# A change to a kernel

A Trainium2 kernel in Tile. Each change is traced through the code before it is run; then its result is given, and at the end why.

## The inputs

From the reference program:

~~~python
D_MODEL = 2048
BATCH = 1
SEQ = 256
DEPTH = 1
MEM_LEN = 256
D_MIX = D_MODEL
POOL_WIDTH = D_MIX // 4
POOL_WINDOWS = (2, 4, 8, 16)
POOL_GROUPS = len(POOL_WINDOWS)
POOL_GROUP_DIM = POOL_WIDTH // POOL_GROUPS
MLA_V_DIM = 128
MLA_HEADS = (D_MIX // 2) // MLA_V_DIM
MLA_NOPE_DIM = 128
MLA_ROPE_DIM = 64
MLA_QK_DIM = MLA_NOPE_DIM + MLA_ROPE_DIM
Q_LORA_RANK = 512
KV_LORA_RANK = 256
X_HEADS = 4
X_WIDTH = D_MIX // 4
X_HEAD_DIM = X_WIDTH // X_HEADS
D_FF = 5632
CONV_WIDTH = 3
ROPE_THETA = 10000.0
NORM_EPS = 1e-6
Q_BLOCK = 128
IN_COLS = POOL_WIDTH + Q_LORA_RANK + KV_LORA_RANK + MLA_ROPE_DIM + X_WIDTH
IN_SPLITS = (
    POOL_WIDTH,
    POOL_WIDTH + Q_LORA_RANK,
    POOL_WIDTH + Q_LORA_RANK + KV_LORA_RANK,
    POOL_WIDTH + Q_LORA_RANK + KV_LORA_RANK + MLA_ROPE_DIM,
)
kernel_name = "hybrid_pool_mla_memxattn_convglu"
_drawn_inputs = setup_inputs
def setup_inputs(seed: int = 0) -> dict:
    key = jax.random.key(seed)
    ks = jax.random.split(key, 24)
    f32 = jnp.float32
    L = DEPTH
    def nrm(k, shape, scale):
        return jax.random.normal(k, shape, f32) * scale
    def gain(k, n):
        return 1.0 + 0.02 * jax.random.normal(k, (L, n), f32)
    return {
        "x": nrm(ks[0], (BATCH, SEQ, D_MODEL), 1.0),
        "mem": nrm(ks[1], (BATCH, MEM_LEN, D_MODEL), 1.0),
        "g_mix": gain(ks[2], D_MODEL),
        "w_in": nrm(ks[3], (L, D_MODEL, IN_COLS), D_MODEL ** -0.5),
        "g_q_lat": gain(ks[4], Q_LORA_RANK),
        "w_q_up": nrm(ks[5], (L, Q_LORA_RANK, MLA_HEADS * MLA_QK_DIM), Q_LORA_RANK ** -0.5),
        "g_kv_lat": gain(ks[6], KV_LORA_RANK),
        "w_kv_up": nrm(ks[7], (L, KV_LORA_RANK, MLA_HEADS * (MLA_NOPE_DIM + MLA_V_DIM)), KV_LORA_RANK ** -0.5),
        "g_q_mla": gain(ks[8], MLA_QK_DIM),
        "g_k_mla": gain(ks[9], MLA_QK_DIM),
        "w_pool": nrm(ks[10], (L, POOL_GROUPS, POOL_GROUP_DIM, POOL_GROUP_DIM), POOL_GROUP_DIM ** -0.5),
        "pool_scale": 1.0 + 0.1 * jax.random.normal(ks[11], (L, POOL_WIDTH), f32),
        "g_mem": gain(ks[12], D_MODEL),
        "w_mem_kv": nrm(ks[13], (L, D_MODEL, 2 * X_WIDTH), D_MODEL ** -0.5),
        "g_q_x": gain(ks[14], X_HEAD_DIM),
        "g_k_x": gain(ks[15], X_HEAD_DIM),
        "w_o": nrm(ks[16], (L, D_MIX, D_MODEL), D_MIX ** -0.5),
        "g_ffn": gain(ks[17], D_MODEL),
        "w_gate": nrm(ks[18], (L, D_MODEL, D_FF), D_MODEL ** -0.5),
        "w_up": nrm(ks[19], (L, D_MODEL, D_FF), D_MODEL ** -0.5),
        "conv_w": nrm(ks[20], (L, CONV_WIDTH, D_FF), CONV_WIDTH ** -0.5),
        "conv_b": nrm(ks[21], (L, D_FF), 0.01),
        "w_down": nrm(ks[22], (L, D_FF, D_MODEL), D_FF ** -0.5),
    }
def setup_inputs(seed=0):
    import zlib
    import numpy as np
    out = dict(_drawn_inputs(seed))
    spreads = {}
    factors = {'g_mix': 5.477,
     'g_q_lat': 8.0,
     'g_kv_lat': 8.0,
     'g_q_mla': 8.0,
     'g_k_mla': 8.0,
     'g_mem': 8.0,
     'g_q_x': 8.0,
     'g_k_x': 8.0,
     'g_ffn': 4.067,
     'conv_b': 26.708}
    for name, (base, spread) in spreads.items():
        noise = np.random.default_rng([zlib.crc32(name.encode()), seed]).standard_normal(out[name].shape)
        drawn = base * np.exp(spread * noise) if base else spread * noise
        out[name] = __import__('jax').numpy.asarray(drawn.astype(out[name].dtype))
    for name, factor in factors.items():
        out[name] = (out[name] * factor).astype(out[name].dtype)
    return out
~~~

## The kernel

This version passes the check below. Parts that the changes do not touch are left out, as marked.

~~~python
import math
from contextlib import ExitStack
import numpy as np
import concourse.bass as bass
import concourse.tile as tile
from concourse import mybir
from concourse._compat import with_exitstack
from concourse.masks import make_causal_mask, make_identity
F32 = mybir.dt.float32
F32R = mybir.dt.float32r
BF16 = mybir.dt.bfloat16
AF = mybir.ActivationFunctionType
ALU = mybir.AluOpType
AX = mybir.AxisListType
P = 128
T = 256
NT = 2
D = 2048
KD = D // P
H = 8
NOPE = 128
ROPE = 64
QK = NOPE + ROPE
QR = 512
KVR = 256
XH = 4
XD = 128
DFF = 5632
KF = DFF // P
M = 256
EPS = 1e-6
WINDOWS = (2, 4, 8, 16)
STG = 2048
HS = 1024
NN = 512
PAIRS = KF // 2
KIND = "pSSSsSSSSSsSSSSSSSSSpp"
ORDER = (0, 1, 15, 2, 3, 16, 4, 5, 21, 17, 6, 7, 18, 8, 9, 19, 10, 11, 20, 12, 13, 14)
AWAY = (15, 16, 17, 18, 19, 20)
SEVEN = tuple(j for j, k in zip(ORDER, KIND) if k != "p")
SUMMED = tuple((c, j) for c in range(2) for j, k in zip(ORDER, KIND) if k == "S")
VEC = [
    ("g_mix", KD), ("g_ffn", KD), ("g_q_lat", QR // P), ("g_kv_lat", KVR // P),
    ("gq_nope", 1), ("gk_nope", 1), ("g_q_x", 1), ("g_k_x", 1), ("pool_scale", 4),
    ("cw0", KF), ("cw1", KF), ("cw2", KF), ("conv_b", KF),
]
VOFF = {}
_o = 0
for _n, _w in VEC:
    VOFF[_n] = _o
    _o += _w
NVEC = _o
TAB = {"cos": (0, NT * 32), "sin": (64, NT * 32), "gq": (128, 64), "gk": (192, 64), "edge": (256, 64)}
NTAB = 320
@with_exitstack
def layer(ctx, tc, xT_d, xn_d, memT_d, vec_d, tab_d, w_z_d, w_mqkr_d, w_q_d, w_kv_d, w_mem_d, w_pool_d, w_o_d,
          w_g_d, w_u_d, w_dn_d, out_d):
    nc = tc.nc
    const = ctx.enter_context(tc.tile_pool(name="const", bufs=1))
    stage = ctx.enter_context(tc.tile_pool(name="stage", bufs=1))
    psm = ctx.enter_context(tc.tile_pool(name="psm", bufs=4, space=bass.MemoryType.PSUM))
    psa = ctx.enter_context(tc.tile_pool(name="psa", bufs=4, space=bass.MemoryType.PSUM))
    uid = [0]
    def nm(s):
        uid[0] += 1
        return f"{s}_{uid[0]}"
    def ps_main():
        return psm.tile([P, 512], F32, tag="m", name=nm("psm"))
    def ps_aux():
        return psa.tile([P, 512], F32, tag="a", name=nm("psa"))
    def load_w(src, n, cut=STG, kept=False):
        raw = stage.tile([P, STG], F32, tag="wr", name=nm("wr"), bufs=3)
        for c in range(0, n, cut):
            keep(nc.sync.dma_start(raw[:, c:min(n, c + cut)], src[:, c:min(n, c + cut)]), kept)
        return raw[:]
    def keep(ins, on=True):
        return tc.keep_in_program_order(ins) if on else ins
    def split_w(raw, o, n, cut=HS, kept=False, shift=0):
        hi = stage.tile([P, HS + 64], F32R, tag="wh", name=nm("wh"), bufs=4)[:, shift:shift + HS]
        lo = stage.tile([P, HS + 64], F32R, tag="wl", name=nm("wl"), bufs=4)[:, shift:shift + HS]
        for c in range(0, n, cut):
            e = min(n, c + cut)
            keep(nc.scalar.copy(hi[:, c:e], raw[:, o + c:o + e]), kept)
            keep(nc.vector.tensor_tensor(lo[:, c:e], raw[:, o + c:o + e], hi[:, c:e].bitcast(F32), op=ALU.subtract),
                 kept)
        return hi, lo
    def two(act, k):
        if callable(act):
            return act(k)[:, 0], act(k)[:, 1]
        return act[:, k, 0:T], act[:, k, T:2 * T]
    def rounds(act, k, low):
        m = act(k)
        h, l = (m[:, 0], m[:, 1]) if len(m.shape) == 3 else (m[:, 0:T], m[:, T:2 * T])
        return (h,) if low else (h, l)
    def gemm_t(ps, raw, o, act, ks, first=True, last=True, between=None):
        ks = list(ks)
        nk = HS // P
        cs = range(0, len(ks), nk)
        for c in cs:
            kc = ks[c:c + nk]
            parts = split_w(raw, o + c * P, len(kc) * P, shift=16 if c // nk % 2 else 48)
            lows = (False, True) if c // nk % 2 == 0 else (True, False)
            for low in lows:
                for i, k in enumerate(kc):
                    for a, m in enumerate(rounds(act, k, low)):
                        nc.tensor.matmul(ps, parts[low][:, i * P:(i + 1) * P], m,
                                         start=first and c + i + a == 0 and not low,
                                         stop=last and c == cs[-1] and i == len(kc) - 1 and low == lows[1],
                                         skip_group_check=True)
            if between is not None and c == 0:
                between()
    def gemm_z(ps, raw, act, between, low_first):
        nk = HS // P
        parts = [split_w(raw, c * HS, HS, shift=16 if c else 48) for c in range(KD // nk)]
        for low in ((True, False) if low_first else (False, True)):
            for k in range(KD):
                i = k % nk
                for a, m in enumerate(rounds(act, k, low)):
                    keep(nc.tensor.matmul(ps, parts[k // nk][low][:, i * P:(i + 1) * P], m,
                                          start=k + a == 0 and low == low_first,
                                          stop=k == KD - 1 and low != low_first, skip_group_check=True))
            if low == low_first:
                between()
    def gemm_pair(pss, raws, act, between=None):
        nk = HS // P
        for s, (ps, raw) in enumerate(zip(pss, raws)):
# ... lines 127 to 129 left out
            for low in ((False, True) if s == 0 else (True, False)):
                for k in range(KD):
                    i = k % nk
                    for a, m in enumerate(rounds(act, k, low)):
                        nc.tensor.matmul(ps, parts[k // nk][low][:, i * P:(i + 1) * P], m,
                                         start=k + a == 0 and low == (s == 1), stop=k == KD - 1 and low == (s == 0),
                                         skip_group_check=True)
    def gemm_n(pss, hi, lo, act, k0, first, last, kept=False, by_span=False):
        nk, n = hi.shape[1], hi.shape[2]
        nj = len(pss[0])
# ... lines 140 to 143 left out
        for i in range(nk):
            for tt, j in order:
# ... lines 146 to 149 left out
                keep(nc.tensor.matmul(ps, xh, lo[:, i, o], start=False, stop=last and i == nk - 1), kept)
    def split_act(dst, src, scale=None, kept=False):
        h, l = (dst[:, 0], dst[:, 1]) if len(dst.shape) == 3 else (dst[:, 0:T], dst[:, T:2 * T])
        if scale is None:
            nc.scalar.copy(h, src)
            nc.vector.tensor_tensor(l, src, h.bitcast(F32), op=ALU.subtract)
        else:
            keep(nc.scalar.activation(h, src, AF.Copy, scale=scale), kept)
            keep(nc.vector.scalar_tensor_tensor(l, src, scale, h.bitcast(F32), op0=ALU.mult, op1=ALU.subtract), kept)
    vec = const.tile([P, NVEC + KD], F32, name="vec")[:, :NVEC]
    def v(name, i=0):
        o = VOFF[name] + i
        return vec[:, o:o + 1]
    eps = const.tile([P, 1], F32, name="eps")
    nc.vector.memset(eps[:], EPS)
    def rsqrt_(dst, src, scale):
        nc.scalar.activation(dst, src, AF.Sqrt, bias=eps[:], scale=scale)
        nc.vector.reciprocal(dst, dst)
    big = ctx.enter_context(tc.tile_pool(name="big", bufs=1))
    mix = ExitStack()
    mp = mix.enter_context(tc.tile_pool(name="mix", bufs=1))
    identf = mp.tile([P, P], F32, name="identf")
    identb = mp.tile([P, P], BF16, name="identb")
    cmask = mp.tile([P, P], BF16, name="cmask")
    ones = mp.tile([P, P], F32, name="ones")
    nc.vector.memset(ones[:], 1.0)
    x0 = mp.tile([P, 64 + KD * T], F32, tag="x", name="x0")
    xT = x0[:, 64:].rearrange("p (k t) -> p k t", t=T)
    small = mp.tile([P, 192], F32, name="small")
    so = [0]
    def sm(n):
        o = so[0]
        so[0] += n
        return small[:, o:o + n]
    def tok():
        return mp.tile([P, 512], F32, tag="tok", name=nm("tok"), bufs=3)
    def s4():
        return mp.tile([P, 4, T], F32, tag="s4", name=nm("s4"), bufs=2)
    class SumSq:
        def __init__(self):
            self.acc = mp.tile([P, 2, T], F32, tag="ssacc", name=nm("ssacc"), bufs=1)
            self.first = True
        def add(self, ch):
            sq = s4()
            keep(nc.scalar.activation(sq[:], ch, AF.Square))
            if self.first:
                keep(nc.vector.tensor_tensor(self.acc[:], sq[:, 0:2, :], sq[:, 2:4, :], op=ALU.add))
            else:
                for h in (0, 2):
                    keep(nc.vector.tensor_tensor(self.acc[:], self.acc[:], sq[:, h:h + 2, :], op=ALU.add))
            self.first = False
        def done(self):
            nc.vector.tensor_tensor(self.acc[:, 0, :], self.acc[:, 0, :], self.acc[:, 1, :], op=ALU.add)
            return self.acc[:, 0, :]
    def col_sums(ps, src):
        for tt in range(NT):
            nc.tensor.matmul(ps[:, tt:tt + 1], src[:, tt * P:(tt + 1) * P], ones[:, 0:1], start=True, stop=True)
    def head_sq(dst, src):
        sq = mp.tile([P, 512], F32, tag="hsq", name=nm("hsq"), bufs=2)
        s3 = sq[:, :src.shape[1] * src.shape[2]].rearrange("p (h d) -> p h d", h=src.shape[1])
        nc.scalar.activation(s3, src, AF.Square)
        nc.vector.tensor_reduce(dst, s3, axis=AX.X, op=ALU.add)
    def to_features(dst, src, tt, n, scale=None, eng=None, bank=ps_aux):
        ps = bank()
        for i in range(n):
            nc.tensor.transpose(ps[:, i * P:(i + 1) * P], src[:, i * P:(i + 1) * P], identf[:])
        d = dst[:, :, tt * P:(tt + 1) * P]
        p3 = ps[:, :n * P].rearrange("p (i t) -> p i t", t=P)
        if scale is not None:
            nc.scalar.activation(d, p3, AF.Copy, scale=scale)
        elif eng == "v":
            nc.vector.tensor_copy(d, p3)
        else:
            nc.scalar.copy(d, p3)
    KB = 12
    mgs = [big.tile([P, 2, n, T], F32R, tag=t, name="mg") for n, t in ((KB, "act"), (KD - KB, "act2"))]
    def mg(k):
        return mgs[k // KB][:, :, k % KB, :]
    xgs = [mp.tile([P, n, 2 * T], F32R, tag=t, name="xg") for n, t in ((KB, "cat"), (KD - KB, "xgt"))]
    def xg(k):
        return xgs[k // KB][:, k % KB, :]
    def xg2(k):
        return xg(k).rearrange("p (a t) -> p a t", a=2)
    raw0 = stage.tile([P, STG], F32, tag="wr", name=nm("wr"), bufs=3)[:]
# ... lines 234 to 241 left out
    warm = const.tile([P, 1], F32, name="warm")
    nc.scalar.activation(warm[:], eps[:], AF.Sqrt)
    ps = ps_aux()
    for _ in range(10):
        nc.tensor.matmul(ps[:, 0:P], ones[:], ones[:], start=True, stop=True)
    def mem_parts(a, b):
        for j in range(a, b):
            o = 64 - KD + j
            split_act(mg(j), xT[:, j, :], x0[:, o:o + 1], True)
    mv = mp.tile([P, NT, XH, XD], F32, name="mv")
    mqT = mp.tile([P, XH, T], F32, name="mqT")
    mkT = mp.tile([P, XH, M], F32, name="mkT")
    fmk, rm = sm(NT * XH), sm(2)
    ms = SumSq()
    def x_parts(a, b):
        for j in range(a, b):
            split_act(xg(j), xT[:, j, :], v("g_mix", j), True)
# ... lines 259 to 263 left out
        raw = raw0 if c == 0 else load_w(w_mem_d[c], STG, HS if c == 1 else STG)
# ... lines 265 to 280 left out
    ps = ps_aux()
    col_sums(ps, ms.done())
    rsqrt_(rm, ps[:, 0:2], 1.0 / D)
    def mem_key(tt):
        t = tok()
        t3 = t[:].rearrange("p (h d) -> p h d", d=XD)
        f = fmk[:, tt * XH:(tt + 1) * XH]
        nc.scalar.activation(t[:], pss_m[tt][0], AF.Copy, scale=rm[:, tt:tt + 1])
        head_sq(f, t3)
        rsqrt_(f, f, 1.0 / XD)
        nc.vector.tensor_tensor(t3, t3, f.unsqueeze(2).to_broadcast([P, XH, XD]), op=ALU.mult)
        to_features(mkT, t, tt, XH, None, "v", ps_main)
    def mem_val(tt):
        nc.scalar.activation(mv[:, tt], pss_m[tt][1].rearrange("p (h d) -> p h d", d=XD), AF.Copy,
                             scale=rm[:, tt:tt + 1])
    pss_m = pss
    tab = mp.tile([P, NTAB], F32, name="tab")
# ... lines 298 to 301 left out
    rot = mp.tile([P, 2, NT, 4, 32], F32, name="rot")
# ... lines 303 to 313 left out
    def x_load():
        i = len(x_pieces)
        sq = s4()[:].rearrange("p a t -> p (a t)")
        nc.gpsimd.dma_start(sq, xn_d[i // 2][:, (i % 2) * HS:(i % 2 + 1) * HS])
        x_pieces.append(sq)
    def x_square(i):
        sq = x_pieces[i]
        keep(nc.scalar.activation(sq, sq, AF.Square, accum_out=ssq_x[:, i:i + 1]))
    def x_rstd():
        keep(nc.vector.tensor_reduce(rx, ssq_x.rearrange("p (t h) -> p t h", h=2), axis=AX.X, op=ALU.add))
        rsqrt_(rx, rx, 1.0 / D)
        nc.vector.tensor_tensor(rx2, rx, rx, op=ALU.mult)
    NH = 288
    kr = mp.tile([P, NT, ROPE], F32, name="kr")
# ... lines 328 to 331 left out
        raw = load_w(w_mqkr_d[c], 2 * 576)
# ... lines 333 to 346 left out
    rxb = mp.tile([P, T], F32, name="rxb")
    def mq_done():
        x_rstd()
        for tt in range(NT):
            t = tok()
            nc.scalar.copy(t[:, 0:NH], pss[tt][0][:, :NH])
            nc.scalar.copy(t[:, NH:512], pss[tt][1][:, :512 - NH])
            nc.scalar.copy(kr[:, tt, :], pss[tt][1][:, 512 - NH:NH])
            head_sq(fmq3[:, tt], t[:].rearrange("p (h d) -> p h d", d=XD))
            nc.vector.tensor_scalar(fmq3[:, tt], fmq3[:, tt], rx2[:, tt:tt + 1], None, op0=ALU.mult)
# ... lines 357 to 362 left out
        for tt in range(NT):
            nc.vector.tensor_scalar(dx[:, tt * P:(tt + 1) * P], identf[:], rx[:, tt:tt + 1], None, op0=ALU.mult)
        ps = ps_aux()
        nc.tensor.matmul(ps[:, 0:T], ones[:], dx[:, 0:T], start=True, stop=True)
        nc.scalar.copy(rxb[:], ps[:, 0:T])
    class Head:
        def __init__(self, scores, spans, f, v_of, dst):
            self.scores, self.spans, self.f, self.v_of, self.dst = scores, spans, f, v_of, dst
            self.blocks = [(k, i) for k in range(2) for i, (a, b) in enumerate(spans) if b - a > k * P]
        def score(self):
            ps = ps_aux()
            self.scores(ps)
            p = self.p = mp.tile([P, 512], F32, tag="p", name=nm("p"), bufs=2)
            st = mp.tile([P, 8], F32, tag="st", name=nm("st"), bufs=4)
            n = len(self.spans)
            for i, (a, b) in enumerate(self.spans):
                nc.vector.tensor_reduce(st[:, i:i + 1], ps[:, a:b], axis=AX.X, op=ALU.max, negate=True)
            nc.vector.tensor_tensor(st[:, 2:2 + n], st[:, 0:n], self.f, op=ALU.mult)
            for i, (a, b) in enumerate(self.spans):
# ... lines 382 to 386 left out
        def turn(self):
            tp = ps_aux()
            for x, (k, i) in enumerate(self.blocks):
                a = self.spans[i][0]
                keep(nc.tensor.transpose(tp[:, x * P:(x + 1) * P], self.p[:, a + k * P:a + (k + 1) * P], identf[:]))
            self.pT = mp.tile([P, 512], F32, tag="pT", name=nm("pT"), bufs=2)
            nb = len(self.blocks) * P
            nc.scalar.copy(self.pT[:, :nb], tp[:, :nb])
        def values(self):
            nb = len(self.blocks) * P
            o = ps_aux()
            keep(nc.tensor.matmul(o[:, 0:T], self.v_of(0), self.pT[:, 0:T], start=True, stop=False,
                                  skip_group_check=True))
            keep(nc.tensor.matmul(o[:, 2 * T - nb:T] if nb < 2 * T else o[:, 0:T], self.v_of(1), self.pT[:, T:nb],
                                  start=False, stop=True, skip_group_check=True))
            split_act(self.dst, o[:, 0:T])
    def mem_head(h):
        def scores(ps):
            for tt in range(NT):
                keep(nc.tensor.matmul(ps[:, tt * M:(tt + 1) * M], mqT[:, h, tt * P:(tt + 1) * P], mkT[:, h, :],
                                      start=True, stop=True))
        return Head(scores, ((0, M), (M, 2 * M)), fmq3[:, :, h], lambda k: mv[:, k, h, :], catm[:, h, :])
    catm = mp.tile([P, XH, 2 * T], F32R, name="catm")
    mem_heads = [mem_head(h) for h in range(XH)]
    beside = {1: ((0, 0), (1, 0)), 2: ((0, 1),), 3: ((0, 2), (2, 0), (1, 1)), 4: ((1, 2), (3, 0), (2, 1)),
              5: ((2, 2), (3, 1)), 6: ((3, 2),)}
    def mem_steps(m):
        if m == 0:
            mq_done()
        for h, step in beside.get(m, ()):
            (mem_heads[h].score, mem_heads[h].turn, mem_heads[h].values)[step]()
        if m == 6:
            latent_scales()
    dp = ctx.enter_context(tc.tile_pool(name="dram", bufs=1, space=bass.MemoryType.DRAM))
    tsum = dp.tile([P, len(SUMMED), STG], F32, name="tsum")
    def job_place():
        return fp.tile([P, STG], F32, tag="wj", name=nm("wj"), bufs=2)[:]
    def job_load(i, raw):
        keep(nc.gpsimd.dma_start(raw, w_dn_d[SUMMED[i]]))
        return i, raw
    def job_sums(i, raw):
        r = raw.rearrange("p (b n) -> p b n", n=NN)
        for d, a, b in ((1, 0, 1), (0, 2, 0), (2, 2, 1), (3, 3, 2)):
            keep(nc.vector.tensor_tensor(r[:, d], r[:, a], r[:, b], op=ALU.subtract))
        for h in range(2):
            keep(nc.gpsimd.dma_start(tsum[:, i, h * HS:(h + 1) * HS], raw[:, h * HS:(h + 1) * HS]))
    MID = 4
    wa = big.tile([P, 3, STG], F32, tag="act", name="wa")
    wb = big.tile([P, STG], F32, tag="act2", name="wb")
    mid = []
    def mid_jobs(m):
        if m in (2, 3):
            for i in (2 * m - 4, 2 * m - 3):
                mid.append(job_load(i, wa[:, i, :] if i < 3 else wb[:]))
        if m > 2:
            job_sums(*mid.pop(0))
    zl = mp.tile([P, 6, 2 * T], F32R, tag="zl", name="zl")
    zs = mp.tile([P, 2, T], F32, name="zs")
    x1n = mp.tile([P, 64 + NT * D], F32, tag="x", name="x1n")[:, 64:].rearrange("p (t d) -> p t d", d=D)
    for m in range(6):
        raw = load_w(w_z_d[m], STG)
        if m in (1, 3):
            keep(nc.sync.dma_start(x1n[:, m // 2, :], xn_d[m // 2]))
        ps = ps_main()[:, 0:T]
        gemm_z(ps, raw, xg, lambda: mem_steps(m), m % 2 == 1)
        a = zs[:, m // 4, :]
        if m % 4 == 0:
            nc.scalar.activation(a, ps, AF.Square)
        else:
            t = mp.tile([P, T], F32, tag="zsq", name=nm("zsq"), bufs=2)
            nc.scalar.activation(t[:], ps, AF.Square)
            nc.vector.tensor_tensor(a, a, t[:], op=ALU.add)
        split_act(zl[:, m, :], ps, v("g_q_lat", m) if m < 4 else v("g_kv_lat", m - 4))
        mid_jobs(m)
    sl, sl2 = sm(4), sm(4)
    def latent_scales():
        ps = ps_aux()
        for i in range(2):
            col_sums(ps[:, 2 * i:2 * i + 2], zs[:, i, :])
        for i in range(2):
            o = slice(2 * i, 2 * i + 2)
            nc.vector.tensor_tensor(sl[:, o], ps[:, o], rx2, op=ALU.mult)
            rsqrt_(sl[:, o], sl[:, o], 1.0 / (QR if i == 0 else KVR))
            nc.vector.tensor_tensor(sl[:, o], sl[:, o], rx, op=ALU.mult)
        nc.vector.tensor_tensor(sl2, sl, sl, op=ALU.mult)
    sq_, skv, sq2, skv2 = sl[:, 0:2], sl[:, 2:4], sl2[:, 0:2], sl2[:, 2:4]
    zp = mp.tile([P, 4, T], F32, name="zp")
    wp = mp.tile([P, 4 * P], F32, name="wp")
    def pool_in(g):
        raw = load_w(w_z_d[6 + g], STG)
        ps = ps_main()[:, 0:T]
        gemm_z(ps, raw, xg, lambda: mem_steps(6 + g), False) if g == 0 else gemm_t(ps, raw, 0, xg, range(KD))
        nc.vector.tensor_tensor(zp[:, g, :], ps, rxb[:], op=ALU.mult)
    def pool_mix():
        nc.scalar.dma_start(wp[:], w_pool_d)
        cur, w = zp, 1
        for g in range(4):
            nxt = s4()
            nc.vector.tensor_copy(nxt[:, g:4, 0:w], cur[:, g:4, 0:w])
            nc.vector.tensor_tensor(nxt[:, g:4, w:T], cur[:, g:4, w:T], cur[:, g:4, 0:T - w], op=ALU.add)
            cur = nxt
            w *= 2
            s = cur[:, g, :]
            e = TAB["edge"][0] + 16 * g
            nc.vector.tensor_tensor(s[:, 0:16], s[:, 0:16], tab[:, e:e + 16], op=ALU.mult)
            nc.vector.scalar_tensor_tensor(zp[:, g, :], s, 1.0 / w, zp[:, g, :], op0=ALU.mult, op1=ALU.subtract)
    def pool_out():
        for a in range(2):
            ps = ps_aux()
            for g in (2 * a, 2 * a + 1):
                keep(nc.tensor.matmul(ps[:, (g % 2) * T:(g % 2 + 1) * T], wp[:, g * P:(g + 1) * P], zp[:, g, :],
                                      start=True, stop=True))
            for g in (2 * a, 2 * a + 1):
                split_act(cat[:, g, :], ps[:, (g % 2) * T:(g % 2 + 1) * T], v("pool_scale", g))
    qkv = big.tile([P, 24, T], F32, tag="act", name="qkv")
    qnT, knT, krT, qrT = qkv[:, 0:8], qkv[:, 8:16], qkv[:, 16:24], mqT
    nc.gpsimd.memset(krT, 0.0)
    vv = big.tile([P, 8, T], F32, tag="act2", name="vv")[:].rearrange("p a t -> p (a t)").rearrange("p (t h d) -> p t h d", t=NT, h=H)
    ssq = sm(2 * NT * H)
    ssq_n = ssq[:, 0:16].rearrange("p (t h) -> p t h", h=H)
    ssq_r = ssq[:, 16:32].rearrange("p (t h) -> p t h", h=H)
    def rotate(dst, src, s, tt, nh):
        x1, x2 = src[:, :, 0:32], src[:, :, 32:64]
        r = [rot[:, s, tt, i, :].unsqueeze(1).to_broadcast([P, nh, 32]) for i in range(4)]
        tt_ = mp.tile([P, 512], F32, tag="hsq", name=nm("rt"), bufs=2)
        t = tt_[:, :nh * 64].rearrange("p (a h d) -> p a h d", a=2, h=nh)
        for a, b, (ra, rb), op, o in ((x1, x2, (r[0], r[1]), ALU.subtract, 0), (x2, x1, (r[2], r[3]), ALU.add, 32)):
            nc.vector.tensor_tensor(t[:, 0], a, ra, op=ALU.mult)
            nc.vector.tensor_tensor(t[:, 1], b, rb, op=ALU.mult)
            nc.vector.tensor_tensor(dst[:, :, o:o + 32], t[:, 0], t[:, 1], op=op)
    def q_up(n):
        raw = load_w(w_q_d[n], STG)
        pss = [[ps_main()[:]] for _ in range(NT)]
        for i in range(2):
            hi, lo = split_w(raw, i * HS, HS)
            gemm_n(pss, hi.rearrange("p (k n) -> p k n", n=512), lo.rearrange("p (k n) -> p k n", n=512),
                   zl, 2 * i, i == 0, i == 1)
        for tt in range(NT):
            ps = pss[tt][0]
            t = tok()
            if n < 2:
                nc.scalar.copy(t[:], ps)
                head_sq(ssq_n[:, tt, 4 * n:4 * n + 4], t[:].rearrange("p (h d) -> p h d", d=NOPE))
                to_features(qnT[:, 4 * n:4 * n + 4], t, tt, 4, gqk[:, 0:1])
            else:
                t1 = tok()
                nc.scalar.copy(t1[:], ps)
                p3 = t1[:].rearrange("p (h d) -> p h d", d=ROPE)
                head_sq(ssq_r[:, tt, :], p3)
                rotate(t[:].rearrange("p (h d) -> p h d", d=ROPE), p3, 0, tt, H)
                to_features(qrT, t, tt, 4)
    sskr, fk, fkn, fkr = sm(NT), sm(NT * H), sm(NT * H), sm(NT * H)
    krr = mp.tile([P, NT, 1, ROPE], F32, name="krr")
# ... lines 540 to 543 left out
    def kv_up(n):
        raw = load_w(w_kv_d[n], STG)
        for h in range(2):
            pss = [[ps_main()[:]] for _ in range(NT)]
            hi, lo = split_w(raw, h * HS, HS)
            gemm_n(pss, hi.rearrange("p (k n) -> p k n", n=512), lo.rearrange("p (k n) -> p k n", n=512),
                   zl, 4, True, True)
            for tt in range(NT):
                ps = pss[tt][0]
                p3 = ps.rearrange("p (h d) -> p h d", d=128)
                if n == 1:
                    nc.scalar.activation(vv[:, tt, 4 * h:4 * h + 4, :], p3, AF.Copy, scale=skv[:, tt:tt + 1])
                    continue
                t = tok()
                t3 = t[:].rearrange("p (h d) -> p h d", d=NOPE)
                o = slice(tt * H + 4 * h, tt * H + 4 * h + 4)
                nc.scalar.copy(t[:], ps)
                head_sq(fk[:, o], t3)
                nc.vector.tensor_scalar(fk[:, o], fk[:, o], skv2[:, tt:tt + 1], sskr[:, tt:tt + 1],
                                        op0=ALU.mult, op1=ALU.add)
                rsqrt_(fk[:, o], fk[:, o], 1.0 / QK)
                nc.vector.tensor_scalar(fkn[:, o], fk[:, o], skv[:, tt:tt + 1], None, op0=ALU.mult)
                nc.vector.tensor_scalar(fkr[:, o], fk[:, o], rx[:, tt:tt + 1], None, op0=ALU.mult)
                nc.vector.tensor_tensor(t3, t3, fkn[:, o].unsqueeze(2).to_broadcast([P, 4, NOPE]), op=ALU.mult)
                to_features(knT[:, 4 * h:4 * h + 4], t, tt, 4, None, "v")
    pool_in(0)
    mid_jobs(6)
    q_up(2)
    pool_in(1)
    kv_up(0)
    pool_in(2)
    q_up(0)
    pool_in(3)
    cat = mp.tile([P, KB, 2 * T], F32R, tag="cat", name="cat")
    pool_mix()
    q_up(1)
    fq = sm(NT * H)
    fq3 = fq.rearrange("p (t h) -> p t h", h=H)
    nc.vector.tensor_tensor(fq, ssq[:, 0:16], ssq[:, 16:32], op=ALU.add)
    for tt in range(NT):
        nc.vector.tensor_scalar(fq3[:, tt], fq3[:, tt], sq2[:, tt:tt + 1], None, op0=ALU.mult)
    rsqrt_(fq, fq, 1.0 / QK)
    for tt in range(NT):
        nc.vector.tensor_scalar(fq3[:, tt], fq3[:, tt], sq_[:, tt:tt + 1], 1.0 / math.sqrt(QK),
                                op0=ALU.mult, op1=ALU.mult)
    kv_up(1)
    def rope_keys():
        for tt in range(NT):
            t = tok()
            nc.vector.tensor_tensor(t[:].rearrange("p (h d) -> p h d", d=ROPE), krr[:, tt].to_broadcast([P, H, ROPE]),
                                    fkr[:, tt * H:(tt + 1) * H].unsqueeze(2).to_broadcast([P, H, ROPE]), op=ALU.mult)
            ps = ps_aux()
            for i in range(4):
                nc.tensor.transpose(ps[:, i * P:(i + 1) * P], t[:, i * P:(i + 1) * P], identf[:])
            p3 = ps[:].rearrange("p (i t) -> p i t", t=P)
            k4 = krT.rearrange("p (i e) t -> p i e t", e=2)
            for e in range(2):
                r = slice(e * ROPE, (e + 1) * ROPE)
                nc.vector.tensor_copy(k4[r, :, e, tt * P:(tt + 1) * P], p3[r])
    def mla_head(h):
        def scores(ps):
            for tt, (a, n) in enumerate(((0, P), (P, 2 * P))):
                q = slice(tt * P, (tt + 1) * P)
                for l, r, o, b, e in ((qnT[:, h, q], knT[:, h, 0:n], a, True, False),
                                      (qrT[:, h // 2, q], krT[:, h, 0:n], a, False, False),
                                      (identb[:], cmask[:], a + n - P, False, True)):
                    keep(nc.tensor.matmul(ps[:, o:a + n], l, r, start=b, stop=e, skip_group_check=True))
        return Head(scores, ((0, P), (P, 3 * P)), fq3[:, :, h], lambda k: vv[:, k, h, :], cat[:, 4 + h, :])
    mla_heads = [mla_head(h) for h in range(H)]
# ... lines 613 to 631 left out
    FIRST = (1, 3, 4, 6, 7, 9, 10, 12)
    def first_load(i):
        return job_load(MID + i, mp.tile([P, STG], F32, tag=("xgt", "zl")[i % 2], name=nm("wk"))[:])
    waiting = [first_load(i) for i in range(2)]
    parts = [0]
    def first_jobs():
        if parts[0] in FIRST:
            i, raw = waiting.pop(0)
            job_sums(i, raw)
            if i + 2 < MID + len(FIRST):
                waiting.append(first_load(i + 2 - MID))
        parts[0] += 1
    def out_part(i, n, pss, c, o):
        raw = load_w(w_o_d[i, n, c], STG)
        for h in range(2):
            hi, lo = split_w(raw, h * HS, HS)
            w = [t.rearrange("p (k n) -> p k n", n=NN) for t in (hi, lo)]
            k = c * 4 + h * 2
            act, k = (cat, 4 + k) if i else (cat, k) if k < 4 else (catm, k - 4)
# ... lines 651 to 656 left out
    def out_add(n, pss):
        for tt in range(NT):
            x = x1n[:, tt, n * NN:(n + 1) * NN]
            nc.vector.tensor_tensor(x, x, pss[tt][0], op=ALU.add)
    pss = {}
    for n, c in ((0, 1), (1, 1), (0, 0), (1, 0), (2, 0), (2, 1), (3, 0), (3, 1)):
        begun = n in pss
        if not begun:
            pss[n] = [[ps_main()[:]] for _ in range(NT)]
        out_part(0, n, pss[n], c, int(begun))
        if begun:
            out_add(n, pss[n])
    x1s = dp.tile([P, NT, D], F32, name="x1s")
    h2s = [big.tile([P, 2, n, T], F32R, tag=t, name="h2") for n, t in ((KB, "act"), (KD - KB, "act2"))]
    def h2(k):
        return h2s[k // KB][:, :, k % KB, :]
    ssx = const.tile([P, NT, 4], F32, name="ssx")
    def out_done(n, pss):
        out_add(n, pss)
        for tt in range(NT):
            x = x1n[:, tt, n * NN:(n + 1) * NN]
            sq = tok()
            nc.scalar.activation(sq[:], x, AF.Square, accum_out=ssx[:, tt, n:n + 1])
            nc.gpsimd.dma_start(x1s[:, tt, n * NN:(n + 1) * NN], x)
    def turn(n):
        for m in range(4 * n, 4 * n + 4):
            ps = ps_aux()
            for tt in range(NT):
                nc.tensor.transpose(ps[:, tt * P:(tt + 1) * P], x1n[:, tt, m * P:(m + 1) * P], identf[:])
            split_act(h2(m), ps[:, 0:T], v("g_ffn", m))
# ... lines 687 to 689 left out
            out_part(1, n, pss, c, c)
        out_done(n, pss)
        if n:
            turn(n - 1)
    rc = const.tile([P, NT], F32, name="rc")
    r1 = const.tile([P, T], F32, name="r1")
    def x1_rstd():
        nc.vector.tensor_reduce(rc[:], ssx[:], axis=AX.X, op=ALU.add)
        rsqrt_(rc[:], rc[:], 1.0 / D)
        dg = tok()
        for tt in range(NT):
            nc.vector.tensor_scalar(dg[:, tt * P:(tt + 1) * P], identf[:], rc[:, tt:tt + 1], None, op0=ALU.mult)
        ps = ps_aux()
        nc.tensor.matmul(ps[:, 0:T], ones[:], dg[:, 0:T], start=True, stop=True)
        nc.scalar.copy(r1[:], ps[:, 0:T])
    aT = {}
    hold = {}
    def glu(f, psg, psu, home=None):
        g = fp.tile([P, T], F32, tag="g", name=nm("g"), bufs=1)
        keep(nc.vector.tensor_tensor(g[:], psg, r1[:], op=ALU.mult))
        gc = fp.tile([P, T], F32, tag="gc", name=nm("gc"), bufs=1)
        nc.scalar.activation(gc[:], g[:], AF.Identity, bias=v("conv_b", f), scale=v("cw2", f))
        for d, w in ((1, "cw1"), (2, "cw0")):
            nc.vector.scalar_tensor_tensor(gc[:, d:T], g[:, 0:T - d], v(w, f), gc[:, d:T], op0=ALU.mult, op1=ALU.add)
        nc.scalar.activation(gc[:], gc[:], AF.Silu)
        j, e = f // 2, f % 2
        if j not in SEVEN:
            if e == 0:
                aT[j] = fp.tile([P, 2, 2 * T], F32R, name=nm("aT"))
            nc.vector.tensor_tensor(gc[:], psu, gc[:], op=ALU.mult)
            split_act(aT[j][:, e, :], gc[:])
            return
        if e == 0:
            aT[j] = (home if j == PAIRS - 1 else away() if j in AWAY
                     else fp.tile([P, 14, P], F32R, name=nm("aS"))[:])
            hold[j] = fp.tile([P, 8, P], F32, tag="s8", name=nm("s8"), bufs=1)
        elif home is not None:
            aT[j] = home
        s = hold[j]
        o = 0 if e else 6
        nc.vector.tensor_tensor(s[:, o:o + 2, :].rearrange("p a t -> p (a t)"), psu, gc[:], op=ALU.mult)
        if e:
            for d, a, op, b in ((2, 7, ALU.add, 1), (3, 2, ALU.subtract, 6), (4, 6, ALU.subtract, 7),
                                (5, 0, ALU.subtract, 3)):
                nc.vector.tensor_tensor(s[:, d, :], s[:, a, :], s[:, b, :], op=op)
            hi, lo = (aT[j][:, i:i + 7].rearrange("p a t -> p (a t)") for i in (0, 7))
            sf = s[:, 0:7, :].rearrange("p a t -> p (a t)")
            nc.scalar.copy(hi, sf)
            nc.vector.tensor_tensor(lo, sf, hi.bitcast(F32), op=ALU.subtract)
            if j in AWAY:
                nc.gpsimd.dma_start(forms[:, AWAY.index(j)], aT[j])
    forms = dp.tile([P, len(AWAY), 14, P], F32R, name="forms")
    def away():
        return fp.tile([P, 14, P], F32R, tag="aL", name=nm("aL"), bufs=1)[:]
    raws = [load_w(w[0], STG) for w in (w_g_d, w_u_d)]
    pss = [ps_main()[:, 0:T] for _ in range(2)]
    for ps, raw in zip(pss, raws):
        gemm_t(ps, raw, 0, h2, range(8), last=False)
    turn(3)
    for i, (ps, raw) in enumerate(zip(pss, raws)):
        gemm_t(ps, raw, HS, h2, range(8, KD), first=False)
        if i == 0:
            x1_rstd()
    mix.close()
    fp = ctx.enter_context(tc.tile_pool(name="ffn", bufs=1))
    begun = MID + len(FIRST)
    job = job_load(begun, job_place())
    late = len(SUMMED) - begun
    job_at = {1 + i * (KF - 7) // (late - 1): begun + i for i in range(late)}
    for f in range(1, KF):
        rows = [load_w(w[f], STG, kept=True) for w in (w_g_d, w_u_d)]
        behind = (lambda p=pss: glu(0, *p)) if f == 1 else None
        pss = [ps_main()[:, 0:T] for _ in range(2)]
# ... lines 763 to 765 left out
        if f in job_at:
            now, n = job, job_at[f] + 1
            job = job_load(n, job_place()) if n < len(SUMMED) else None
            job_sums(*now)
    dn = big.tile([P, 12, NN], F32, tag="act", name="dn")
    aS = big.tile([P, 14, P], F32R, tag="act2", name="aS")
    glu(KF - 1, *pss, aS[:])
    cnt = [0]
    def load_dn(src, a=0):
        cnt[0] += 1
        n = cnt[0] % 6
        raw = (dn[:, 4:8].rearrange("p b n -> p (b n)") if n == 0 else job_place() if n % 3 == 1
               else stage.tile([P, STG], F32, tag="wr", name=nm("wr"), bufs=3)[:])
        nc.sync.dma_start(raw[:, a:STG], src[:, a:STG])
        return raw
    def prod(ps, a, b, first, last):
        nc.tensor.matmul(ps, a[0], b[0], start=first, stop=False)
        nc.tensor.matmul(ps, a[1], b[0], start=False, stop=False)
        nc.tensor.matmul(ps, a[0], b[1], start=False, stop=last)
    def plain(c, j, own, first, last, kept, between=None, by_bank=False):
        raw = load_dn(w_dn_d[c, j])
        ws = [split_w(raw, 0, HS, kept=kept)]
        if between is not None:
            between()
        ws.append(split_w(raw, HS, HS, kept=kept))
        order = [(k, t, n) for k in range(2) for t in range(NT) for n in range(2)]
        if by_bank:
            order.sort(key=lambda o: o[1:])
        for k, t, n in order:
            a = [aT[j][:, k, o + t * P:o + (t + 1) * P] for o in (0, T)]
            s = 1 - n
            prod(own[t, n], a, [w[:, s * NN:(s + 1) * NN] for w in ws[k]], first and k == 0, last and k == 1)
    def fetch(j):
        aT[j] = away()
        nc.gpsimd.dma_start(aT[j], forms[:, AWAY.index(j)])
    ready = {}
    def make_sums(c, j):
        raw = load_dn(w_dn_d[c, j])
        r = raw.rearrange("p (b n) -> p b n", n=NN)
        for d, a, b in ((1, r[:, 0], r[:, 1]), (0, r[:, 2], r[:, 0]), (2, r[:, 2], dn[:, 1]), (3, r[:, 3], dn[:, 2])):
            keep(nc.vector.tensor_tensor(dn[:, d], a, b, op=ALU.subtract))
        ready[c, j] = (raw, dn[:, 0:4].rearrange("p b n -> p (b n)"))
    def seven(c, j, own, com, first, last, kept, between):
        if (c, j) in SUMMED:
            raw = load_dn(w_dn_d[c, j], NN)
            sums = load_dn(tsum[:, SUMMED.index((c, j))])
        else:
            raw, sums = ready.pop((c, j))
        b11 = split_w(raw, NN, NN, kept=kept)
        b2 = split_w(raw, 2 * NN, HS, kept=kept)
        if between is not None:
            between()
        t31 = split_w(sums, 0, HS, kept=kept)
        t24 = split_w(sums, HS, HS, kept=kept)
        for (b, s), f, ps, own_ in (((b11, 0), 6, com[0], False), ((b2, 0), 5, own[0, 1], True),
                                    ((b2, 1), 0, own[0, 0], True), ((t31, 1), 2, com[1], False),
                                    ((t31, 0), 4, com[3], False), ((t24, 0), 3, com[2], False),
                                    ((t24, 1), 1, own[1, 0], True)):
            prod(ps, [aT[j][:, i + f, :] for i in (0, 7)], [w[:, s * NN:(s + 1) * NN] for w in b],
                 first and not own_, last and not own_)
    def common(c, com, step):
        v1, u2, u3, u5 = (dn[:, i, :] for i in range(4))
        if step == 0:
            for t in range(NT):
                for n in range(2):
                    o = c * HS + n * NN
                    nc.sync.dma_start(dn[:, 8 + 2 * t + n, :], x1s[:, t, o:o + NN])
        elif step == 1:
            keep(nc.scalar.copy(v1, com[0]))
            for u, a, b in ((u2, v1, com[2]), (u3, u2, com[3]), (u5, u3, com[1]), (u2, u2, com[1])):
                keep(nc.vector.tensor_tensor(u, a, b, op=ALU.add))
        else:
            for i, u in enumerate((v1, u2, u3, u5)):
                t = i // 2
                keep(nc.vector.scalar_tensor_tensor(dn[:, 8 + i, :], u, rc[:, t:t + 1], dn[:, 8 + i, :],
                                                    op0=ALU.mult, op1=ALU.add))
    def finish(c, own, eng):
        for t in range(NT):
            for n in range(2):
                o = dn[:, 8 + 2 * t + n, :]
                keep(nc.vector.scalar_tensor_tensor(o, own[t, n], rc[:, t:t + 1], o, op0=ALU.mult, op1=ALU.add))
                eng.dma_start(out_d[t][:, c * HS + n * NN:c * HS + (n + 1) * NN], o)
    done = None
    for c in range(2):
        own_ps, com_ps = (ps_main, ps_aux) if c else (ps_aux, ps_main)
        own = {(t, n): own_ps()[:] for t in range(NT) for n in range(2)}
        com = None
        rest = [j for j in ORDER if j in AWAY]
        fetch(rest.pop(0))
        for i, j in enumerate(ORDER):
            kept = c > 0 or i > 1
            between = None
            if i == 0 and done is not None:
                between = lambda o=done: finish(0, o, nc.gpsimd)
            elif i >= PAIRS - 2:
                between = lambda s=i - PAIRS + 3: common(c, com, s)
            elif KIND[i + 1] == "s":
                between = lambda j=ORDER[i + 1]: make_sums(c, j)
            if j in SEVEN:
                if com is None:
                    com = [com_ps()[:] for _ in range(4)]
                seven(c, j, own, com, j == SEVEN[0], j == SEVEN[-1], kept, between)
                if j in AWAY and rest:
                    fetch(rest.pop(0))
            else:
                plain(c, j, own, i == 0, i == PAIRS - 1, kept, between, i == PAIRS - 1)
            if i == PAIRS - 6:
                common(c, None, 0)
        done = own
    finish(1, done, nc.sync)
def _pack(**i):
    a = {n: np.asarray(x) for n, x in i.items()}
    f32 = np.float32
    def cols(w):
        k, m = w.shape[0] // P, w.shape[1] // P
        return np.ascontiguousarray(w.reshape(k, P, m, P).transpose(2, 1, 0, 3)).reshape(m, P, k * P)
    def rows(w, nk):
        k, n = w.shape[0] // P, w.shape[1]
        return np.ascontiguousarray(w.reshape(k // nk, nk, P, n).transpose(0, 2, 1, 3)).reshape(k // nk, P, nk * n)
    def feat(x):
        return np.ascontiguousarray(x.T.reshape(-1, P, x.shape[0]).transpose(1, 0, 2))
    def per_part(x):
        return x.reshape(-1, P).T
# ... lines 889 to 903 left out
    tok = lambda t: t.reshape(NT, P, half).transpose(1, 0, 2).reshape(P, NT * half)
# ... lines 905 to 932 left out
def kernel(**inputs):
# ... lines 934 to 938 left out
    for name, x in _pack(**inputs).items():
        arrays[f"in_{name}"] = x
        args.append(nc.dram_tensor(f"in_{name}", x.shape, F32, kind="ExternalInput").ap())
    args.append(nc.dram_tensor("out_t", (NT, P, D), F32, kind="ExternalOutput").ap())
# ... lines 943 to 947 left out
~~~

## The check

Each version is built for the chip and then run in the instruction-level simulator with its race detector on. The run must end, and the outputs must be finite and agree with the reference within bounds. A version can fail by a data race, a semaphore race, a deadlock, NaN or inf, wrong values, a read of memory that it has not written, or a refusal by the build. The simulator fills memory that was never written with NaN and refuses most reads of bytes that still belong to an earlier tile. Tile gives a tile its slot at its first write; tiles of one tag take their slots in the order in which the code first writes them, while other ready work may be reordered; a deadlock over slots is found when the kernel is built.

## Change 1, to the kernel above

~~~diff
--- before.py
+++ after.py
@@ -34,10 +34,11 @@
 HS = 1024
 NN = 512
 PAIRS = KF // 2
-KIND = "pSSSsSSSSSsSSSSSSSSSpp"
-ORDER = (0, 1, 15, 2, 3, 16, 4, 5, 21, 17, 6, 7, 18, 8, 9, 19, 10, 11, 20, 12, 13, 14)
-AWAY = (15, 16, 17, 18, 19, 20)
+KIND = "pSSSsSSSSSsSSSSsSSSSpp"
+ORDER = (0, 1, 16, 2, 3, 4, 17, 5, 21, 6, 18, 7, 8, 9, 19, 10, 11, 12, 20, 13, 14, 15)
+AWAY = (16, 17, 18, 19, 20)
 SEVEN = tuple(j for j, k in zip(ORDER, KIND) if k != "p")
+FORM = (5, 0, 6, 1, 2, 3, 4)
 SUMMED = tuple((c, j) for c in range(2) for j, k in zip(ORDER, KIND) if k == "S")
 VEC = [
     ("g_mix", KD), ("g_ffn", KD), ("g_q_lat", QR // P), ("g_kv_lat", KVR // P),
@@ -421,8 +422,8 @@
     tsum = dp.tile([P, len(SUMMED), STG], F32, name="tsum")
     def job_place():
         return fp.tile([P, STG], F32, tag="wj", name=nm("wj"), bufs=2)[:]
-    def job_load(i, raw):
-        keep(nc.gpsimd.dma_start(raw, w_dn_d[SUMMED[i]]))
+    def job_load(i, raw, eng=nc.gpsimd):
+        keep(eng.dma_start(raw, w_dn_d[SUMMED[i]]))
         return i, raw
     def job_sums(i, raw):
         r = raw.rearrange("p (b n) -> p b n", n=NN)
@@ -430,16 +431,15 @@
             keep(nc.vector.tensor_tensor(r[:, d], r[:, a], r[:, b], op=ALU.subtract))
         for h in range(2):
             keep(nc.gpsimd.dma_start(tsum[:, i, h * HS:(h + 1) * HS], raw[:, h * HS:(h + 1) * HS]))
-    MID = 4
     wa = big.tile([P, 3, STG], F32, tag="act", name="wa")
-    wb = big.tile([P, STG], F32, tag="act2", name="wb")
+    mid_places = [wa[:, i, :] for i in range(2)]
+    MID = len(mid_places)
     mid = []
     def mid_jobs(m):
-        if m in (2, 3):
-            for i in (2 * m - 4, 2 * m - 3):
-                mid.append(job_load(i, wa[:, i, :] if i < 3 else wb[:]))
-        if m > 2:
-            job_sums(*mid.pop(0))
+        for i in {5: (0,), 6: (1,)}.get(m, ()):
+            job_sums(*mid[i])
+        for i in {4: (0,), 5: (1,)}.get(m, ()):
+            mid.append(job_load(i, mid_places[i], nc.sync))
     zl = mp.tile([P, 6, 2 * T], F32R, tag="zl", name="zl")
     zs = mp.tile([P, 2, T], F32, name="zs")
     x1n = mp.tile([P, 64 + NT * D], F32, tag="x", name="x1n")[:, 64:].rearrange("p (t d) -> p t d", d=D)
@@ -569,6 +569,7 @@
     pool_in(0)
     mid_jobs(6)
     q_up(2)
+    mid_jobs(7)
     pool_in(1)
     kv_up(0)
     pool_in(2)
@@ -705,7 +706,8 @@
     aT = {}
     hold = {}
     def glu(f, psg, psu, home=None):
-        g = fp.tile([P, T], F32, tag="g", name=nm("g"), bufs=1)
+        bank = ps_aux()
+        g = bank[:, 0:T]
         keep(nc.vector.tensor_tensor(g[:], psg, r1[:], op=ALU.mult))
         gc = fp.tile([P, T], F32, tag="gc", name=nm("gc"), bufs=1)
         nc.scalar.activation(gc[:], g[:], AF.Identity, bias=v("conv_b", f), scale=v("cw2", f))
@@ -722,20 +724,25 @@
         if e == 0:
             aT[j] = (home if j == PAIRS - 1 else away() if j in AWAY
                      else fp.tile([P, 14, P], F32R, name=nm("aS"))[:])
-            hold[j] = fp.tile([P, 8, P], F32, tag="s8", name=nm("s8"), bufs=1)
+            hold[j] = fp.tile([P, 5, P], F32, tag="s5", name=nm("s5"), bufs=1), bank[:, T:T + P]
         elif home is not None:
             aT[j] = home
-        s = hold[j]
-        o = 0 if e else 6
-        nc.vector.tensor_tensor(s[:, o:o + 2, :].rearrange("p a t -> p (a t)"), psu, gc[:], op=ALU.mult)
-        if e:
-            for d, a, op, b in ((2, 7, ALU.add, 1), (3, 2, ALU.subtract, 6), (4, 6, ALU.subtract, 7),
-                                (5, 0, ALU.subtract, 3)):
-                nc.vector.tensor_tensor(s[:, d, :], s[:, a, :], s[:, b, :], op=op)
-            hi, lo = (aT[j][:, i:i + 7].rearrange("p a t -> p (a t)") for i in (0, 7))
-            sf = s[:, 0:7, :].rearrange("p a t -> p (a t)")
-            nc.scalar.copy(hi, sf)
-            nc.vector.tensor_tensor(lo, sf, hi.bitcast(F32), op=ALU.subtract)
+        s, a21 = hold[j]
+        a12, s3, s4, s5, a22 = (s[:, i, :] for i in range(5))
+        if not e:
+            nc.vector.tensor_tensor(a22, psu[:, 0:P], gc[:, 0:P], op=ALU.mult)
+            nc.vector.tensor_tensor(a21, psu[:, P:T], gc[:, P:T], op=ALU.mult)
+        else:
+            a11, s2 = bank[:, T:T + P], bank[:, T + P:2 * T]
+            for d, o in ((a11, 0), (a12, P)):
+                nc.vector.tensor_tensor(d, psu[:, o:o + P], gc[:, o:o + P], op=ALU.mult)
+            for d, a, op, b in ((s2, a21, ALU.add, a12), (s3, s2, ALU.subtract, a22), (s4, a22, ALU.subtract, a21),
+                                (s5, a11, ALU.subtract, s3)):
+                nc.vector.tensor_tensor(d, a, b, op=op)
+            for src, i, n in ((s[:].rearrange("p a t -> p (a t)"), 0, 5), (bank[:, T:2 * T], 5, 2)):
+                hi, lo = (aT[j][:, o + i:o + i + n].rearrange("p a t -> p (a t)") for o in (0, 7))
+                nc.scalar.copy(hi, src)
+                nc.vector.tensor_tensor(lo, src, hi.bitcast(F32), op=ALU.subtract)
             if j in AWAY:
                 nc.gpsimd.dma_start(forms[:, AWAY.index(j)], aT[j])
     forms = dp.tile([P, len(AWAY), 14, P], F32R, name="forms")
@@ -817,10 +824,10 @@
             between()
         t31 = split_w(sums, 0, HS, kept=kept)
         t24 = split_w(sums, HS, HS, kept=kept)
-        for (b, s), f, ps, own_ in (((b11, 0), 6, com[0], False), ((b2, 0), 5, own[0, 1], True),
-                                    ((b2, 1), 0, own[0, 0], True), ((t31, 1), 2, com[1], False),
-                                    ((t31, 0), 4, com[3], False), ((t24, 0), 3, com[2], False),
-                                    ((t24, 1), 1, own[1, 0], True)):
+        for (b, s), f, ps, own_ in (((b11, 0), FORM[6], com[0], False), ((b2, 0), FORM[5], own[0, 1], True),
+                                    ((b2, 1), FORM[0], own[0, 0], True), ((t31, 1), FORM[2], com[1], False),
+                                    ((t31, 0), FORM[4], com[3], False), ((t24, 0), FORM[3], com[2], False),
+                                    ((t24, 1), FORM[1], own[1, 0], True)):
             prod(ps, [aT[j][:, i + f, :] for i in (0, 7)], [w[:, s * NN:(s + 1) * NN] for w in b],
                  first and not own_, last and not own_)
     def common(c, com, step):
~~~

### Trace

1. The hunks, in order.
- Constants: `KIND` gains a third "s" at index 15; `ORDER` is permuted; `AWAY` drops 15; `FORM` is new. `SUMMED`, `forms` and `tsum` shrink.
- `job_load` takes an engine argument.
- `wb` (tag "act2") goes; `MID` becomes 2; loads into `wa[:, 0]`, `wa[:, 1]` run on `nc.sync`.
- `mid_jobs(7)` is added.
- `glu`: `g` moves from SBUF to a `ps_aux()` bank (tag "a", 4 slots).
- `glu`: `hold[j]` becomes a 5-block SBUF tile plus a PSUM slice; a21, a11, s2 live in PSUM; forms are reordered.
- `seven`: form indices go through `FORM`.

2. Do `KIND` and `ORDER` fit? By index: 0 p, 1-3 S, 4 s, 5-9 S, 10 s, 11-14 S, 15 s, 16-19 S, 20-21 p. That is 22 = `PAIRS`. Plain pairs are 0, 14, 15; "s" pairs are 3, 18, 10. There are 16 "S", so `SUMMED` has 32 entries. `ORDER` holds 0 to 21 once each. `make_sums` runs at i = 3, 9, 14 and `ready.pop` at 4, 10, 15. It writes `dn[:, 0:4]`; the readers of the earlier sums (`t31`, `t24` splits at i = 4, 10) precede it in the code. `common` step 1 reuses those blocks at i = 20, after i = 15 and after the last `seven` at i = 19. The chain is consistent.

3. The single "aL" slot. `AWAY` pairs sit at indices 2, 6, 8, 10, 14, 18; index 8 is pair 21, which is `home`, so the away ones are 16, 17, 18, 19, 20 at 2, 6, 10, 14, 18. `fetch(16)` precedes the loop; `fetch(17)` follows `seven` of 16, and so on to 20. Each fetch comes after the last matmul on the previous form in TensorE order, so no slot cycle arises. All five are in `SEVEN`, so `glu` writes `forms[:, 0..4]` first.

4. The jobs. `mid_jobs(4)` loads 0; `mid_jobs(5)` sums `mid[0]`, then loads 1; `mid_jobs(6)` sums `mid[1]`; `mid_jobs(7)` matches no key. `first_load` gives jobs 2 and 3, then 4 to 9 under `i + 2 < 10`. `begun` = 10, `late` = 22, and `job_at` keys are 1 + 37i//21: 1, 2, 4, 6, ..., 38 for i = 21. The step exceeds 1, so the 22 keys are distinct and below 44; every `tsum[:, 0..31]` is written. The number of `first_jobs` calls is in left-out lines, and `FIRST` is unchanged.

5. Can `wa` get its "act" slot? It waits on `mgs[0]`, whose readers are the memory projection before the `m` loop. A `nc.sync` load at m = 4 follows all `w_mem_d` loads on that queue, so it blocks nothing they need. `qkv` takes the slot next: its first write `nc.gpsimd.memset(krT, 0.0)` is written before `mid_jobs(6)`, whose `tsum` stores on the same GpSimd queue read `wa`. Before the change `job_sums` of job 3 at m = 6 used `wb`, so `wa` was free by m = 5. Now the release of `wa` needs stores traced after the memset. The memset is not wrapped in `keep`, and Tile may reorder ready work while a tile waits for its slot; the kept stores can be placed ahead. The Vector subtractions of job 1 need only the load. The next `qkv` writer is `q_up(0)`/`kv_up(0)`, after `mid_jobs(6)`; `q_up(2)` writes `qrT`, which is `mqT`. No forced cycle results. The unwritten `wa[:, 2]` is never read.

6. Are the PSUM operands legal? The Trainium skill, page "PSUM — Partial Sum Buffer", allows VectorE fp32 writes to PSUM and at most one PSUM tensor input per instruction, a second being read as zeros.
- `g = psg * r1`: one PSUM input, PSUM output.
- `scalar_tensor_tensor(gc, g, v, gc)`: `g` only.
- a22, a21, a11, a12: `psu` only, `gc` is SBUF.
- s2 = a21 (PSUM) + a12 (SBUF); s3 = s2 (PSUM) − a22 (SBUF); s4 = a22 − a21 (PSUM); s5 = a11 (PSUM) − s3 (SBUF).
- `lo = src − hi`: `src` is PSUM in the second trip, `hi` SBUF.
Every instruction has one PSUM input at most, and no matmul reads PSUM.

7. Bank layout and lifetime. With T = 256: `g` is columns 0:256, a21 is 256:384 of the even bank; a11 is 256:384 and s2 384:512 of the odd bank, so `bank[:, 256:512]` is fully written before the copy. `hold[j]` keeps the even bank's slice, so odd `glu` reads a21 from the right tile. Two "a" tiles are live per pair, out of 4 slots. In the loop the gemms use `ps_main`; `gemm_pair` has left-out lines. The `x1_rstd` bank is released by `nc.scalar.copy(r1...)`. For the last pair, banks of f = 42 and 43 are live when `own` (c = 0) takes four "a" slots; their release needs only `glu(43)`, whose matmuls precede the down projection. No cycle.

8. Bank conflicts. ScalarE reads `g` while VectorE reads it too: the `Identity` activation writes `gc`, which both Vector ops read, so they are ordered. a21's write depends on `gc` after `Silu`. In the odd bank, `nc.scalar.copy(hi, bank[:, T:2T])` against s3 and s5, which read s2 and a11 on VectorE, is read against read; the same skill page counts that as a collision. The preceding ScalarE copy reads `s[:]`, so it waits on s3, s4, s5 finishing; what orders the bank copy is that Tile serializes two engines on one bank within a tile. The first `lo` touches no PSUM, the second waits on `hi`. The conflict closes.

9. Stale written-bits. Vector writes leave them alone. The next matmuls into "a" banks are `own` in `plain` at i = 0 with `start=first and k == 0`, and `com` with `first and not own_`. Each group opens with a start over a whole 512-column bank.

10. The mapping. Old indices: 0 a11, 1 a12, 2 = s7 + s1, 3 = s2 − s6, 4 = s6 − s7, 5 = s0 − s3, 6 a22, 7 a21 (even trip wrote 6:8). New formulas are identical: s2 = a21 + a12, s3 = s2 − a22, s4 = a22 − a21, s5 = a11 − s3. New positions: a12 0, s3 1, s4 2, s5 3, a22 4, a11 5, s2 6. Old to new: 0→5, 1→0, 2→6, 3→1, 4→2, 5→3, 6→4, which is `FORM`. All five blocks of `s` are written before the copy. For tag "s5" with one slot, the next pair's a22 write waits for reads by `hi`/`lo` that precede it in code.

11. Space in `ffn`, per partition. Before: plain 0, 13, 14 at 4096 B; own `aS` tiles for 22 − 3 − 6 − 1 = 12 pairs. After: plain 0, 14, 15; 22 − 3 − 5 − 1 = 13 pairs, +7168 B. `g` frees 1024 B and s8→s5 frees 4096 − 2560 = 1536 B. Net growth is 4608 B. The total: stage 3×8192 + 8×4352 = 59392; big 24576 + 8192 = 32768; ffn 13×7168 + 12288 + 7168 + 16384 + 1024 + 2560 = 132608; const about 1300. That sums to about 226070 B; before, about 221460 B. The passing figure exceeds 208 KiB (212992 B), so that reserve cannot be the bound for this build; against 224 KiB = 229376 B, from the skill page "SBUF — State Buffer", 3300 B remain. Const in bytes: `vec` (222 + 16... NVEC = 16+16+4+2+4+4+176 = 222)×4 = 952, `r1` 1024, four small tiles at most 128 each 512, total 2488. The corrected total is 227256 B, 2120 B below 229376. The exact usable bound is not printed.

12. No certain fault appears. The riskiest new access is the ScalarE read of `bank[:, T:2 * T]`, closed by Tile, which serializes two engines on one bank within a tile. The open risks are the SBUF margin, then the memset waiting on `wa`. The forecast is a pass.

Verdict before the run: it passes the check (chance of passing: 62 in 100).

### Result

The version deadlocked.

~~~text
DeadlockException: Deadlock detected!
Tile qkv_1377 (needed by I-1378, InstMemset from kernel.py::503) is waiting for a slot of tag 'act' of pool 'big' (bufs=1); all of that tag's slots are held by wa_844.
Tile psa_248_1828 (needed by I-1829, InstMatmult from kernel.py::216) is waiting for a slot of tag 'a' of pool 'psa' (bufs=4); all of that tag's slots are held by psa_219_1652, psa_222_1669, psa_229_1704, psa_232_1721.
Tile tok_272_1974 (needed by I-1975, InstTensorCopy from kernel.py::528) is waiting for a slot of tag 'tok' of pool 'mix' (bufs=3); all of that tag's slots are held by tok_246_1823, tok_249_1834, tok_269_1963.
Tile wh_319_2209 (needed by I-2211, InstTensorCopy from kernel.py::84) is waiting for a slot of tag 'wh' of pool 'stage' (bufs=4); all of that tag's slots are held by wh_289_2042, wh_295_2076, wh_308_2144, wh_315_2183.
Tile wr_355_2415 (needed by I-2416, InstDMACopy from kernel.py::75) is waiting for a slot of tag 'wr' of pool 'stage' (bufs=3); all of that tag's slots are held by wr_318_2207, wr_329_2271, wr_343_2345.
If the tiles on a line above must be live at the same time, raise bufs= for their tag or give some of them another tag.
  line 950, in kernel: with _tile.TileContext(nc) as tc:
~~~

## Trying a fix

The first line of the message is the root: `qkv_1377` needs the "act" slot for `nc.gpsimd.memset(krT, 0.0)` (I-1378), and `wa_844` holds it. Step 5 of the trace saw this pair and dismissed it. The change puts job 1 in `wa[:, 1]` and sums it at `mid_jobs(6)`, written after the memset; before, the job summed there lay in `wb`. The stores of job 1 are kept in program order on the memset's GpSimd queue, so they stay behind a memset that waits for them. The `psa`, `tok`, `wh` and `wr` lines fit work backed up behind `qkv`, such as the `knT` copies of `kv_up(0)`. The first write of `qkv` has to follow the last use of `wa`. Moving the memset after `mid_jobs(6)` supplies that and keeps the smaller job storage.

~~~diff
--- before.py
+++ after.py
@@ -501,5 +501,4 @@
     qkv = big.tile([P, 24, T], F32, tag="act", name="qkv")
     qnT, knT, krT, qrT = qkv[:, 0:8], qkv[:, 8:16], qkv[:, 16:24], mqT
-    nc.gpsimd.memset(krT, 0.0)
     vv = big.tile([P, 8, T], F32, tag="act2", name="vv")[:].rearrange("p a t -> p (a t)").rearrange("p (t h d) -> p t h d", t=NT, h=H)
     ssq = sm(2 * NT * H)
@@ -569,4 +568,5 @@
     pool_in(0)
     mid_jobs(6)
+    nc.gpsimd.memset(krT, 0.0)
     q_up(2)
     mid_jobs(7)
~~~

Every access to `wa` now precedes the memset in the code, so the slot can be released before `qkv` asks for it. `q_up(2)` writes `mqT`, and `kv_up(0)` and `rope_keys` still come after the memset, so `krT` is zero in time. No storage is added. What the deadlock may have hidden is the new PSUM operands in `glu`; they recount cleanly, so a pass is more likely than not. Chance of passing: 74 in 100.

The patched version passed the check.

The pass confirms that writing the memset after the last stores from `wa` removes the deadlock, and that neither the SBUF total nor the PSUM operands of `glu` hid a second fault the check finds; the patched version was not run on a chip. The patch cures the fault for the check. It gives up no part of the change. The printed code shows no second place to mend.

## Why change 1 failed

In a tag with one slot, the next tile's first write waits until every use of the old tile is done. If one of those uses is held in program order behind that write on the same engine, neither can go first. Here the job 1 stores are wrapped in `keep` and the memset is not. That the stores stay behind the memset is inferred from the order of the lines and the message, and the run that passed with only the memset moved bears it out.

In the passing kernel the same memset was safe. Jobs 0 to 2 in `wa` were summed at m = 3, 4, 5, ahead of it, and the m = 6 job used `wb`.

On a chip. The build stops while the instructions are being ordered, so no program exists and nothing reaches a chip.

The trace in hindsight. Step 5 quoted the hazard, "the release of `wa` needs stores traced after the memset", then dismissed it: "the kept stores can be placed ahead". That reordering was assumed, not shown, and the step's conclusion "No forced cycle results" is false. It should have ranked first in step 12.

Other corrections:
- Step 3 wrongly counts index 8 among the `AWAY` positions before correcting it. They are 2, 6, 10, 14, 18.
- Step 9 lists `com` among the next matmuls into "a" banks. At c = 0 `com` comes from `ps_main`, and only at c = 1 from `ps_aux`; the conclusion stands.
- Step 11 garbles the column count of `vec` ("222 + 16..." in one bracket with 222). The tile has `NVEC + KD` = 222 + 16 = 238 columns, so its figure of 952 B is right.
- The space risk, ranked first in step 12, did not arise: the patched version has the same `ffn` tiles and passes.

To carry over. When a change moves the last reader of a tile in a one-slot tag, find the first write of the tag's next tile. If that write is written earlier on the same engine and kept readers of the old tile are held in program order behind it, expect a slot deadlock at build rather than a rescue by reordering.
